# A change to a kernel

A Trainium2 kernel in raw Bass. Each change is traced through the code before it is run; then its result is given, and at the end why.

## The inputs

From the reference program:

~~~python
D_MODEL = 1024
BATCH = 1
SEQ = 512
DEPTH = 2
PLE_DIM = 256
N_EVEN = (DEPTH + 1) // 2
N_ODD = DEPTH // 2
A_WIDTH = D_MODEL // 2
A_GROUPS = 4
A_GROUP_DIM = A_WIDTH // A_GROUPS
A_CHUNK = 128
B_HEADS = 4
B_HEAD_DIM = (D_MODEL // 2) // B_HEADS
B_WIDTH = B_HEADS * B_HEAD_DIM
B_CONV = 4
B_CHUNK = 64
C_HEADS = 8
C_HEAD_DIM = D_MODEL // (2 * C_HEADS)
C_VALUE_DIM = 2 * C_HEAD_DIM
Q_BLOCK = 128
D_FF = 4 * D_MODEL
EVEN_IN = 2 * A_WIDTH + 4 * B_WIDTH + 2 * B_HEADS
NORM_EPS = 1e-6
RES_SCALE = 0.5
CHUNK = 64
CONV_DIM = D_MODEL // 2
CONV_WIDTH = 3
HG_HEADS = 4
HG_DK = 128
HG_DV = (D_MODEL // 2) // HG_HEADS
HG_FDIM = HG_HEADS * HG_DK
HG_WIDTH = HG_HEADS * HG_DV
SB_HEADS = 16
SB_HEAD_DIM = D_MODEL // SB_HEADS
SB_WIDTH = SB_HEADS * SB_HEAD_DIM
D_FF_2 = 4 * D_MODEL
N_EVEN_2 = (DEPTH + 1) // 2
N_ODD_2 = DEPTH // 2
AB_IN = 3 * CONV_DIM + 2 * HG_FDIM + 2 * HG_WIDTH
AB_MIX = CONV_DIM + HG_WIDTH
EPS = 1e-6
_drawn_inputs = setup_inputs
def setup_inputs(seed=0):
    out = dict(first_inputs(seed))
    for name, value in second_inputs(seed + 1).items():
        if name != "x":
            out[name + "_2"] = value
    return out
def setup_inputs(seed=0):
    import zlib
    import numpy as np
    out = dict(_drawn_inputs(seed))
    spreads = {}
    factors = {'gmlp_v_gain': 3.249,
     'attn_q_gain': 2.854,
     'attn_k_gain': 3.046,
     'ln_ple': 4.688,
     'norm_mix_2': 6.713,
     'norm_mlp_2': 46.01,
     'hg_norm_2': 200.0,
     'lb_logits_2': 8.0,
     'q_norm_2': 200.0,
     'k_norm_2': 200.0,
     'w_qkv_2': 8.0,
     'w_out_c_2': 8.0}
    for name, (base, spread) in spreads.items():
        noise = np.random.default_rng([zlib.crc32(name.encode()), seed]).standard_normal(out[name].shape)
        drawn = base * np.exp(spread * noise) if base else spread * noise
        out[name] = __import__('jax').numpy.asarray(drawn.astype(out[name].dtype))
    for name, factor in factors.items():
        out[name] = (out[name] * factor).astype(out[name].dtype)
    return out
~~~

## The kernel

This version passes the check below. Parts that the changes do not touch are left out, as marked.

~~~python
import math
from contextlib import ExitStack
import concourse.bass as bass
from concourse import mybir
F32 = mybir.dt.float32
F32R = mybir.dt.float32r
I32 = mybir.dt.int32
U32 = mybir.dt.uint32
ALU = mybir.AluOpType
ACT = mybir.ActivationFunctionType
AX_X = mybir.AxisListType.X
P = 128
T = 512
NT = T // P
D = 1024
ND = D // P
DFF = 4096
EPS = 1e-6
# ... lines 19 to 24 stand in the diff
        assert len(set(self.names)) == len(self.names)
    def __call__(self, name):
        assert self.names[self.n % len(self.names)] == name, (self.names[self.n % len(self.names)], name)
        self.n += 1
        return self.sem, 1
    def at(self, unit, name):
        return self.sem, unit * len(self.names) + self.names.index(name) + 1
    def before(self, unit):
        return self.sem, unit * len(self.names)
def vector_rows():
    rows, at = [], 0
    index = {}
# ... lines 37 to 44 left out
        index[name] = at
# ... lines 46 to 48 left out
def program(nc: bass.Bass, dram, out, upto="end"):
    rows, col, n_tables = vector_rows()
    ctx = ExitStack()
    with ctx:
        def sb(name, shape, dt=F32):
            return ctx.enter_context(nc.sbuf_tensor(name, shape, dt))
        def sem(name):
            return ctx.enter_context(nc.semaphore(name))
        h = sb("h", [P, ND, T])
        x_hi = sb("x_hi", [P, ND, T], F32R)
        x_lo = sb("x_lo", [P, ND, T], F32R)
        m_hi = sb("m_hi", [P, ND, T], F32R)
        m_lo = sb("m_lo", [P, ND, T], F32R)
        w_raw = sb("w_raw", [P, 4, ND, P])
        w_hi = sb("w_hi", [P, 4, ND, P], F32R)
        w_lo = sb("w_lo", [P, 4, ND, P], F32R)
        sq = sb("sq", [P, 2, T])
        rb = sb("rb", [P, 2, T])
        tt = sb("tt", [P, 3, T])
        ident = sb("ident", [P, P])
        ones = sb("ones", [P, P])
# ... lines 70 to 85 left out
        ps = [ctx.enter_context(nc.psum_tensor(f"ps{i}", [P, T], F32)) for i in range(2)]
        pair = [ctx.enter_context(nc.psum_tensor(f"pair{i}", [P, 2, T], F32)) for i in range(3)]
# ... lines 88 to 92 left out
        bank_free = [sem(f"bank_free{j}") for j in range(4)]
# ... lines 94 to 98 left out
        def done(q, j):
            return mm_done, 4 * q + j + 1
        def freed(q, j):
            return bank_free[j], q + 1
        def exp_and_ln():
            nc.scalar.preload_act_table_set("natural_log_exp_and_others")
        class Phases:
            def __init__(self, eng, me):
                self.eng, self.me, self.n = eng, me, 0
# ... lines 108 to 115 left out
        quads, n_quads = {}, 0
# ... lines 117 to 129 left out
        proj_w = {"out_e": dram["w_out_e"][0], "out_o": dram["w_out_o"][0], "out_ab": dram["w_out_ab_2"][0],
                  "out_c": dram["w_out_c_2"][0], "ple0": dram["w_ple_gate"][0], "ple1": dram["w_ple_gate"][1]}
        gates_w = sb("gates_w", [P, ND, 8])
# ... lines 133 to 138 stand in the diff
        out_sent = sem("out_sent")
# ... lines 140 to 148 left out
        eps_col = small[:, 32:33]
# ... lines 150 to 246 left out
        def mlp_stream(sp, i, quarter):
            w1, w2 = mlp_w[i]
            for n in range(16):
                q = quads[f"mlp{i}"] + 4 * quarter + n // 4
                if n < 8:
                    weight_chunk(sp, q, n % 4, w1[:, bass.ds(quarter * 1024 + n * P, P)])
# ... lines 253 to 259 stand in the diff
            return range(8 + 8 * (n - 8) // 6, 8 + 8 * (n - 7) // 6) if n < 14 else range(0)
        def ada_load_one(queue, layer, quarter, m):
            part, k = divmod(m, ND)
# ... lines 263 to 291 left out
        def dense(pe, q, j, hi, lo, rhs_ready=None, ks=range(ND), wide=False):
            if ks[0] == 0:
                pe.wait_ge(*ready(q, j))
                if j >= 2 and not wide:
                    pe.wait_ge(bank_free[j - 2], q + 1)
                elif not (isinstance(q, int) and q == 0):
                    if j < 2:
                        pe.wait_ge(bank_free[j + 2], q)
                    if wide:
                        pe.wait_ge(bank_free[j], q)
            bank = ps[j] if wide else ps[j % 2]
            for k in ks:
                if rhs_ready is not None:
                    pe.wait_ge(*rhs_ready(k))
                nc.tensor.matmul(bank[:, :], w_hi[:, j, k, :], hi[:, k, :], start=(k == 0), stop=False)
                nc.tensor.matmul(bank[:, :], w_hi[:, j, k, :], lo[:, k, :], start=False, stop=False)
# ... lines 308 to 315 stand in the diff
                    dense(pe, *second, hi, lo, ks=[k - 3], wide=wide)
# ... lines 317 to 419 left out
        def setup_vector(v):
# ... lines 421 to 476 left out
                                         1.0 - LAM_INIT, None, ALU.mult))
# ... lines 478 to 488 stand in the diff
            return sq[:, 0, :] if k == ND - 1 else ps[5 + 2 * (k % 2)][:, :]
        def norm_square(act, i, k):
# ... lines 491 to 496 stand in the diff
                v.wait_ge(*norm_dve.at(i, f"acc{k - 1}"))
            nc.vector.tensor_tensor(rb[:, 1, :], rb[:, 1, :], squares(k), ALU.add).then_inc(*norm_dve(f"acc{k}"))
# ... lines 499 to 504 stand in the diff
                              ("ln_mix_o", 0), ("ln_mlp", 8), ("ln_ple", 8)][i]
                c = col[name] + base + k
                return vt[:, c:c + 1], 0.0
# ... lines 508 to 537 stand in the diff
            v.wait_ge(*norm_act.at(i, "rstd"))
# ... lines 539 to 548 stand in the diff
            if block2_layer is None:
                return 1.0
            c = 48 * block2_layer + 24 * half + 16 + n
            return mod[:, c:c + 1]
        def add_chunk(v, q, j, n, gate, wide=False):
            v.wait_ge(*done(q, j))
            bank = ps[j] if wide else ps[j % 2]
            nc.vector.scalar_tensor_tensor(out=h[:, n, :], in0=bank[:, :], scalar=gate, in1=h[:, n, :],
                                           op0=ALU.mult, op1=ALU.add).then_inc(bank_free[j], 1)
        OUTS = ["out_e", "out_o", "out_ab", "out_c"]
# ... lines 559 to 569 stand in the diff
                    if half and n == 0:
                        pe.wait_ge(out_added, out_count(name, 0, 6))
                    if n >= 2 and n % 2 == 0:
                        pe.wait_ge(out_added, out_count(name, half, n - 2))
                    if n >= 2 and n % 2:
                        pe.wait_ge(*freed(q, j - 1))
# ... lines 576 to 584 stand in the diff
            return done(quads[name] + half, n // 2) if n % 2 else (out_done, out_count(name, half, n))
        def half_added(name, half, n):
# ... lines 587 to 598 stand in the diff
            for n in range(2, 8):
                half_part(pe, name, 1, n, range(4), mixed)
        def project_scalar(act, name, next_norm):
            if name in ("out_e", "out_o"):
                ple_loads(act, 0 if name == "out_e" else 1)
            for n in range(8):
# ... lines 605 to 638 stand in the diff
                        for m in ada_pieces_at(n):
                            ada_load_one(act, i, quarter, m)
                ada_loads(0)
                ada_loads(1)
                for n in range(8):
                    act.wait_ge(*freed(q + n // 4, n % 4))
                    if n >= 3:
# ... lines 646 to 652 stand in the diff
            if next_norm is not None:
# ... lines 654 to 660 stand in the diff
                    v.wait_ge(ada_read, slot + 1)
                for slot in range(2):
                    nc.vector.tensor_copy(small[:, 35:36], ones[:, 0:1]).then_inc(ada_turned, 1)
                    v.wait_ge(ada_turned, slot + 1)
            for u, q, quarter in mlp_quarters(v, i):
                def beside(n):
                    if with_ada(i, quarter):
                        for m in ada_pieces_at(n):
# ... lines 669 to 682 stand in the diff
# ... lines 683 to 692 left out
        p_in = take([NT, 256])
        p_t = take([2, T])
        ple_gate = take([2, T])
        ple_pe = Steps(sem("ple_pe"), ["p0", "p1"] + [f"proj{n}" for n in range(8)])
        ple_act = Steps(sem("ple_act"), ["p0", "p1"])
        ple_dve = Steps(sem("ple_dve"), [f"mul{n}" for n in range(8)] + ["add"])
        def ple_loads(act, i):
            act.dma_start(ple_w[:, :, :], dram["w_ple_proj"][i].rearrange("(k p) n -> p k n", p=P)).then_inc(ple_load, 16)
            act.dma_start(p_in[:, :, :], dram["p"][i][0].rearrange("(b p) n -> p b n", p=P)).then_inc(ple_load, 16)
        def ple_tensor(pe, i, norm_before):
            q = quads[f"ple{i}"]
            pe.wait_ge(ple_load, 32 * i + 32)
            for k in range(2):
                for b in range(NT):
                    last = nc.tensor.transpose(ps[3 + k][:, b * P:(b + 1) * P], p_in[:, b, k * P:(k + 1) * P], ident[:, :])
# ... lines 708 to 716 stand in the diff
                    pe.wait_ge(*ple_dve.at(i, f"mul{n - 2}"))
                for k in range(2):
# ... lines 719 to 745 stand in the diff
                nc.vector.tensor_tensor(tt[:, n % 3, :], ps[3 + n % 2][:, :], ple_gate[:, n % 2, :],
# ... lines 747 to 757 stand in the diff
            nc.scalar.activation(tmp, src, ACT.Ln, scale=scale, bias=eps_col).then_inc(*steps(f"{name}_ln"))
            act.wait_ge(*steps.at(unit, f"{name}_ln"))
            nc.scalar.activation(dst, tmp, ACT.Exp, scale=-0.5).then_inc(*steps(f"{name}_rs"))
# ... lines 761 to 919 left out
        BESIDE = {"s0": (0, 4), "s1": (4, 4), "a1": (8, 2), "b1": (10, 2), "a2": (12, 2), "b2": (14, 2), "a3": (16, 2),
# ... lines 921 to 1081 left out
                def taken(dst, bank, step, n=T):
                    act.wait_ge(*delta_pe.at(u, {"y": "turn"}.get(step[0], step[0]) + step[1:]))
                    nc.scalar.activation(dst, ps[bank][:, 0:n], ACT.Copy).then_inc(*delta_act(step))
# ... lines 1085 to 1130 left out
        def delta_vector(v):
# ... lines 1132 to 1213 left out
            for u in range(4):
# ... lines 1215 to 1226 left out
                nc.vector.tensor_tensor(dl_at, ps[4][:, :], dl_dtb, ALU.mult).then_inc(*delta_dve("at"))
# ... lines 1228 to 1293 left out
                else:
# ... lines 1295 to 1302 stand in the diff
                self.k_rooted = Steps(sem(f"{name}_k_root"), ["sq", "k_ln", "k_rs"])
                self.v_nat, self.q_n, self.k_n = (sem(f"{name}_{x}") for x in ("v_nat", "q_n", "k_n"))
            def chunk(self, x, w):
                n = QKV_ORDER.index((x, w))
                return quads[self.quad] + n // 4, n % 4
            def part(self, pe, x, w, ks):
                if w >= 8:
# ... lines 1310 to 1325 stand in the diff
                            (("k", u + 2, range(3, 6)), ("k", u + 2, range(6, 8))))[i][half]
# ... lines 1327 to 1345 left out
            def v_turn(self, pe, w, bank_read):
                pe.wait_ge(*freed(*self.chunk("v", w)))
                if w < 7:
# ... lines 1349 to 1367 stand in the diff
                if w >= 8:
# ... lines 1369 to 1393 left out
        at_q, at_k = [take([T]) for _ in range(2)], [take([T]) for _ in range(2)]
        at_v, at_nat = take([T]), take([T])
# ... lines 1396 to 1399 left out
        at_eyes = sb("at_eyes", [P, 2, P], F32R)
# ... lines 1401 to 1407 stand in the diff
        at_mix = Steps(sem("at_mix"), ["o_raw", "o_sq", "o_ln", "o_rs"])
        at_o_t, at_o_hi, at_o_lo = sem("at_o_t"), sem("at_o_hi"), sem("at_o_lo")
# ... lines 1410 to 1414 left out
        def attn_tensor(pe):
# ... lines 1416 to 1441 left out
                last.then_inc(at_pv, 1)
# ... lines 1443 to 1449 stand in the diff
            f.part(pe, "q", 1, range(3, 8))
# ... lines 1451 to 1475 left out
        def attn_scalar(act):
# ... lines 1477 to 1491 left out
            def o_root(u, bank):
                act.wait_ge(at_o_summed, u + 1)
# ... lines 1494 to 1500 stand in the diff
            f.k_root(act, 0, ps[7])
# ... lines 1502 to 1505 left out
            for g in range(N_ITEMS):
# ... lines 1507 to 1520 left out
                nc.scalar.activation(at_w[:, 0:b + 1, b * P:(b + 1) * P],
                                     pair[g % 3][:, 0, 0:n].rearrange("p (k t) -> p k t", t=P), ACT.Copy).then_inc(at_kept, 1)
# ... lines 1523 to 1529 stand in the diff
            o_root(7, ps[6])
            o_high(7)
        def attn_vector(v):
# ... lines 1533 to 1555 left out
            def turned_o(u):
                v.wait_ge(*at_mix.at(u, "o_rs"))
                nc.vector.scalar_tensor_tensor(out=tt[:, 0, :], in0=at_o, scalar=sub_gain, in1=at_rb, op0=ALU.mult,
# ... lines 1559 to 1569 stand in the diff
                u, i, b, n = item(g)
# ... lines 1571 to 1575 left out
                nc.vector.tensor_scalar(p0, p0, at_col(g, "inv")[:, 0:1], None, ALU.mult).then_inc(*at_share("p0"))
# ... lines 1577 to 1583 stand in the diff
                if i == 1 and u:
                    turned_o(u - 1)
                if i == 1 and u < 7:
# ... lines 1587 to 1592 stand in the diff
        st_q, st_k = [take([T]) for _ in range(2)], [take([T]) for _ in range(2)]
        st_v, st_nat = take([T]), take([T])
# ... lines 1595 to 1601 stand in the diff
        st_item = Steps(sem("st_item"), ["sp", "sum", "lb", "lw"])
# ... lines 1603 to 1663 left out
        def stick_scalar(act):
# ... lines 1665 to 1688 left out
            for g in range(N_ITEMS):
# ... lines 1690 to 1704 left out
# ... lines 1705 to 1712 stand in the diff
        def stick_vector(v):
# ... lines 1714 to 1721 left out
            for g in range(N_ITEMS):
# ... lines 1723 to 1729 left out
                for r in range(2):
# ... lines 1731 to 1736 stand in the diff
# ... lines 1737 to 1741 left out
# ... lines 1742 to 1747 stand in the diff
# ... lines 1748 to 1778 left out
        HGRN_BESIDE = [(0, 6), (6, 4), (10, 6), (16, 4), (20, 4), (24, 4), (28, 4)]
# ... lines 1780 to 2109 left out
        def norm(i):
            return (lambda e: norm_tensor(e, i), lambda e: norm_scalar(e, i), lambda e: norm_vector(e, i))
        def project(name, next_norm, mixed, layer2=None):
# ... lines 2113 to 2123 stand in the diff
        if has("gmlp"):
            plan += [("", norm(0)), ("loose", (gmlp_tensor, gmlp_scalar, gmlp_vector))]
        if has("delta"):
            plan += [("loose", (delta_tensor, delta_scalar, delta_vector))]
# ... lines 2128 to 2144 stand in the diff
            plan += [("loose", project("out_ab", 7, mixed_by(hout_dve, 4), 0))]
# ... lines 2146 to 2148 left out
            plan += [("loose", norm(8)), ("loose", (stick_tensor, stick_scalar, stick_vector))]
# ... lines 2150 to 2232 left out
~~~

## The check

Each version is built for the chip and then run in the instruction-level simulator with its race detector on. The run must end, and the outputs must be finite and agree with the reference within bounds. A version can fail by a data race, a semaphore race, a deadlock, NaN or inf, wrong values, a read of memory that it has not written, or a refusal by the build. The simulator fills memory that was never written with NaN and refuses most reads of bytes that still belong to an earlier tile.

## Change 1, to the kernel above

~~~diff
--- before.py
+++ after.py
@@ -19,6 +19,7 @@
 BIG = 1e34
 LAM_INIT = 0.8 - 0.6 * math.exp(-0.3)
 LEVELS = 7
+LAST_QUARTER = "last"
 class Steps:
     def __init__(self, sem, names):
         self.sem, self.names, self.n = sem, list(names), 0
@@ -133,6 +134,7 @@
         gates_hi = sb("gates_hi", [P, ND, 8], F32R)
         gates_lo = sb("gates_lo", [P, ND, 8], F32R)
         gates_b = sb("gates_b", [P, 8])
+        rs = sb("rs", [P, T])
         x_load, small_load, iota_done = sem("x_load"), sem("small_load"), sem("iota_done")
         ple_load = sem("ple_load")
         ada_load = [sem(f"ada_load{i}") for i in range(4)]
@@ -253,7 +255,7 @@
                 else:
                     weight_chunk(sp, q, n % 4, w2[bass.ds(quarter * 1024, 1024), (n - 8) * P:(n - 7) * P])
         def with_ada(i, quarter):
-            return i < 2 and not isinstance(quarter, int)
+            return i < 2 and quarter is not LAST_QUARTER
         def ada_pieces_at(n):
             if n < 8:
                 return range(n, n + 1)
@@ -308,8 +310,10 @@
                 last = nc.tensor.matmul(bank[:, :], w_lo[:, j, k, :], hi[:, k, :], start=False, stop=(k == ND - 1))
             if ks[-1] == ND - 1:
                 last.then_inc(mm_done, 1)
-        def dense_pair(pe, first, second, hi, lo, rhs_ready, wide=False):
+        def dense_pair(pe, first, second, hi, lo, rhs_ready, wide=False, within=None):
             for k in range(ND + 3):
+                if k == 5 and within in RAW_INTO:
+                    norm_tensor(pe, within)
                 if k < ND:
                     dense(pe, *first, hi, lo, rhs_ready, ks=[k], wide=wide)
                 if k >= 3:
@@ -478,11 +482,18 @@
             link(nc.vector.tensor_copy(gates_hi[:, :, :], gates_w[:, :, :]))
             link(nc.vector.tensor_tensor(gates_lo[:, :, :], gates_w[:, :, :], gates_hi[:, :, :].bitcast(F32), ALU.subtract))
         norm_pe = Steps(sem("norm_pe"), ["sum"])
-        norm_act = Steps(sem("norm_act"), [f"sq{k}" for k in range(ND)] + ["ln", "rstd"] + [f"hi{k}" for k in range(ND)])
-        norm_dve = Steps(sem("norm_dve"), [f"acc{k}" for k in range(1, ND - 1)] + ["t0", "t1"]
-                         + sum(([f"lo{k}", f"t{k + 2}"] for k in range(6)), []) + ["lo6", "lo7"])
+        norm_act = Steps(sem("norm_act"), [f"sq{k}" for k in range(ND)] + ["ln", "rstd"])
+        norm_dve = Steps(sem("norm_dve"), [f"acc{k}" for k in range(1, ND - 1)])
+        full_act = Steps(sem("full_act"), [f"hi{k}" for k in range(ND)])
+        full_dve = Steps(sem("full_dve"), ["t0", "t1"] + sum(([f"lo{k}", f"t{k + 2}"] for k in range(6)), []) + ["lo6", "lo7"])
+        raw_hi, raw_lo = sem("raw_hi"), sem("raw_lo")
+        X, M = (x_hi, x_lo), (m_hi, m_lo)
+        RAW_INTO = {1: X, 2: X, 3: M, 4: M, 5: M}
+        FULL = [0, 6, 7, 8, 9]
         def normed(i):
-            return lambda k: norm_dve.at(i, f"lo{k}")
+            if i in RAW_INTO:
+                return lambda k: (raw_lo, ND * (i - 1) + k + 1)
+            return lambda k: full_dve.at(FULL.index(i), f"lo{k}")
         def squares(k):
             if k == 0:
                 return rb[:, 1, :]
@@ -491,6 +502,16 @@
             if k >= 2:
                 act.wait_ge(*norm_dve.at(i, f"acc{max(k - 2, 1)}"))
             nc.scalar.activation(squares(k), h[:, k, :], ACT.Square).then_inc(*norm_act(f"sq{k}"))
+            if i in RAW_INTO:
+                nc.scalar.activation(RAW_INTO[i][0][:, k, :], h[:, k, :], ACT.Identity, scale=norm_gain(i, k)[0]
+                                     ).then_inc(raw_hi, 1)
+        def raw_low(v, i, k):
+            if i in RAW_INTO:
+                hi, lo = RAW_INTO[i]
+                v.wait_ge(raw_hi, ND * (i - 1) + k + 1)
+                nc.vector.scalar_tensor_tensor(out=lo[:, k, :], in0=h[:, k, :], scalar=norm_gain(i, k)[0],
+                                               in1=hi[:, k, :].bitcast(F32), op0=ALU.mult, op1=ALU.subtract
+                                               ).then_inc(raw_lo, 1)
         def norm_add(v, i, k):
             v.wait_ge(*norm_act.at(i, f"sq{k}"))
             if k >= 2:
@@ -499,6 +520,10 @@
         def norm_add_behind(v, i, k):
             if k >= 2:
                 norm_add(v, i, k - 1)
+            if k >= 1:
+                raw_low(v, i, k - 1)
+            if k == ND - 1:
+                raw_low(v, i, k)
         def norm_gain(i, k):
             if i < 6:
                 name, base = [("ln_mix_e", 0), ("ln_mlp", 0), ("ln_ple", 0),
@@ -508,30 +533,36 @@
             n = i - 6
             s = 24 * n + k
             return mod_gain[:, 8 * n + k:8 * n + k + 1], mod[:, s:s + 1]
+        def norm_bank(i):
+            return ps[4] if i in (1, 4) else ps[2]
         def norm_tensor(pe, i):
             pe.wait_ge(*norm_dve.at(i, "acc6"))
-            nc.tensor.matmul(ps[2][:, :], ones[:, :], rb[:, 1, :], start=True, stop=False)
+            nc.tensor.matmul(norm_bank(i)[:, :], ones[:, :], rb[:, 1, :], start=True, stop=False)
             pe.wait_ge(*norm_act.at(i, "sq7"))
-            nc.tensor.matmul(ps[2][:, :], ones[:, :], sq[:, 0, :], start=False, stop=True).then_inc(*norm_pe("sum"))
+            nc.tensor.matmul(norm_bank(i)[:, :], ones[:, :], sq[:, 0, :], start=False, stop=True).then_inc(*norm_pe("sum"))
+        def norm_root(act, i):
+            act.wait_ge(*norm_pe.at(i, "sum"))
+            nc.scalar.activation(rb[:, 1, :], norm_bank(i)[:, :], ACT.Ln, scale=1.0 / D, bias=eps_col
+                                 ).then_inc(*norm_act("ln"))
+            act.wait_ge(*norm_act.at(i, "ln"))
+            nc.scalar.activation(rs[:, :], rb[:, 1, :], ACT.Exp, scale=-0.5).then_inc(*norm_act("rstd"))
         def norm_scalar(act, i):
             if i == 0:
                 for k in range(ND):
                     norm_square(act, i, k)
-            act.wait_ge(*norm_pe.at(i, "sum"))
-            nc.scalar.activation(rb[:, 1, :], ps[2][:, :], ACT.Ln, scale=1.0 / D, bias=eps_col).then_inc(*norm_act("ln"))
-            act.wait_ge(*norm_act.at(i, "ln"))
-            nc.scalar.activation(rb[:, 0, :], rb[:, 1, :], ACT.Exp, scale=-0.5).then_inc(*norm_act("rstd"))
+            norm_root(act, i)
             for k in range(ND):
-                act.wait_ge(*norm_dve.at(i, f"t{k}"))
+                act.wait_ge(*full_dve.at(FULL.index(i), f"t{k}"))
                 nc.scalar.activation(x_hi[:, k, :], tt[:, k % 3, :], ACT.Identity,
-                                     bias=norm_gain(i, k)[1]).then_inc(*norm_act(f"hi{k}"))
+                                     bias=norm_gain(i, k)[1]).then_inc(*full_act(f"hi{k}"))
         def norm_vector(v, i):
+            f = FULL.index(i)
             def full(k):
                 gain, _ = norm_gain(i, k)
                 if k >= 3:
-                    v.wait_ge(*norm_dve.at(i, f"lo{k - 3}"))
-                nc.vector.scalar_tensor_tensor(out=tt[:, k % 3, :], in0=h[:, k, :], scalar=gain, in1=rb[:, 0, :],
-                                               op0=ALU.mult, op1=ALU.mult).then_inc(*norm_dve(f"t{k}"))
+                    v.wait_ge(*full_dve.at(f, f"lo{k - 3}"))
+                nc.vector.scalar_tensor_tensor(out=tt[:, k % 3, :], in0=h[:, k, :], scalar=gain, in1=rs[:, :],
+                                               op0=ALU.mult, op1=ALU.mult).then_inc(*full_dve(f"t{k}"))
             if i == 0:
                 for k in range(1, ND - 1):
                     norm_add(v, i, k)
@@ -539,10 +570,10 @@
             full(0)
             full(1)
             for k in range(ND):
-                v.wait_ge(*norm_act.at(i, f"hi{k}"))
+                v.wait_ge(*full_act.at(f, f"hi{k}"))
                 nc.vector.scalar_tensor_tensor(out=x_lo[:, k, :], in0=tt[:, k % 3, :], scalar=norm_gain(i, k)[1],
                                                in1=x_hi[:, k, :].bitcast(F32), op0=ALU.add,
-                                               op1=ALU.subtract).then_inc(*norm_dve(f"lo{k}"))
+                                               op1=ALU.subtract).then_inc(*full_dve(f"lo{k}"))
                 if k + 2 < ND:
                     full(k + 2)
         def gate_col(block2_layer, half, n):
@@ -559,11 +590,20 @@
         out_done, out_added = sem("out_done"), sem("out_added")
         def out_count(name, half, n):
             return 4 * (2 * OUTS.index(name) + half) + n // 2 + 1
+        def in_bank_0(name, half):
+            return half == 0 and name in ("out_o", "out_c")
+        def half_bank(name, half, n):
+            return ps[0] if in_bank_0(name, half) else ps[n % 2]
         def half_part(pe, name, half, n, places, mixed=None):
             q, j = quads[name] + half, n // 2
+            bank = half_bank(name, half, n)
+            hi, lo = X if name == "out_o" else M
             for k in places:
                 if k == 0:
                     pe.wait_ge(*ready(q, j))
+                if k == 0 and in_bank_0(name, half):
+                    pe.wait_ge(*(half_added(name, half, n - 1) if n else freed(q - 1, 3)))
+                elif k == 0:
                     if n < 2:
                         pe.wait_ge(*freed(q - 1, 2))
                         pe.wait_ge(*freed(q - 1, 3))
@@ -576,9 +616,9 @@
                 if mixed is not None:
                     pe.wait_ge(*mixed(4 * half + k))
                 at, x = 2 * k + n % 2, 4 * half + k
-                nc.tensor.matmul(ps[n % 2][:, :], w_hi[:, j, at, :], m_hi[:, x, :], start=(k == 0), stop=False)
-                nc.tensor.matmul(ps[n % 2][:, :], w_hi[:, j, at, :], m_lo[:, x, :], start=False, stop=False)
-                last = nc.tensor.matmul(ps[n % 2][:, :], w_lo[:, j, at, :], m_hi[:, x, :], start=False, stop=(k == 3))
+                nc.tensor.matmul(bank[:, :], w_hi[:, j, at, :], hi[:, x, :], start=(k == 0), stop=False)
+                nc.tensor.matmul(bank[:, :], w_hi[:, j, at, :], lo[:, x, :], start=False, stop=False)
+                last = nc.tensor.matmul(bank[:, :], w_lo[:, j, at, :], hi[:, x, :], start=False, stop=(k == 3))
             if places[-1] == 3:
                 last.then_inc(mm_done if n % 2 else out_done, 1)
         def half_done(name, half, n):
@@ -587,12 +627,10 @@
             return freed(quads[name] + half, n // 2) if n % 2 else (out_added, out_count(name, half, n))
         def add_half(v, name, half, n, gate):
             v.wait_ge(*half_done(name, half, n))
-            nc.vector.scalar_tensor_tensor(out=h[:, n, :], in0=ps[n % 2][:, :], scalar=gate, in1=h[:, n, :],
-                                           op0=ALU.mult, op1=ALU.add).then_inc(bank_free[n // 2] if n % 2 else out_added, 1)
+            nc.vector.scalar_tensor_tensor(out=h[:, n, :], in0=half_bank(name, half, n)[:, :], scalar=gate,
+                                           in1=h[:, n, :], op0=ALU.mult, op1=ALU.add
+                                           ).then_inc(bank_free[n // 2] if n % 2 else out_added, 1)
         def project_tensor(pe, name, mixed):
-            if name not in ("out_e", "out_ab"):
-                for n in range(8):
-                    half_part(pe, name, 0, n, range(4), mixed)
             for k in range(4):
                 for n in range(2):
                     half_part(pe, name, 1, n, [k], mixed)
@@ -605,34 +643,40 @@
                 act.wait_ge(*half_added(name, 1, n))
                 norm_square(act, next_norm, n)
         def project_vector(v, name, layer2, next_norm):
-            if name not in ("out_e", "out_ab"):
-                for n in range(8):
-                    add_half(v, name, 0, n, gate_col(layer2, 0, n))
             for n in range(8):
                 add_half(v, name, 1, n, gate_col(layer2, 0, n))
                 norm_add_behind(v, next_norm, n)
         mlp_act = Steps(sem("mlp_act"), sum(([f"square{n}", f"hi{n}"] for n in range(8)), []))
         mlp_dve = Steps(sem("mlp_dve"), [f"lo{n}" for n in range(8)])
         relu = sq
-        def mlp_quarters(eng, i):
+        def mlp_tiles(i):
+            return (M, X) if i == 1 else (X, M)
+        def mlp_quarters(eng, i, first_apart=False):
             q, u = quads[f"mlp{i}"], 4 * i
-            with eng.Fori(0, 3) as quarter:
+            if first_apart:
+                yield u, q, 0
+            with eng.Fori(int(first_apart), 3) as quarter:
                 yield u + quarter, q + 4 * quarter, quarter
-            yield u + 3, q + 12, 3
+            yield u + 3, q + 12, LAST_QUARTER
         def is_last(quarter):
-            return isinstance(quarter, int)
+            return quarter is LAST_QUARTER
         def mlp_tensor(pe, i, norm_before):
-            for u, q, quarter in mlp_quarters(pe, i):
-                dense_pair(pe, (q, 0), (q, 1), x_hi, x_lo, normed(norm_before), wide=True)
+            inner, mid = mlp_tiles(i)
+            for u, q, quarter in mlp_quarters(pe, i, i < 2):
+                dense_pair(pe, (q, 0), (q, 1), *inner, normed(norm_before), wide=True,
+                           within=norm_before if isinstance(quarter, int) else None)
                 for n in range(2, 8):
-                    dense(pe, q + n // 4, n % 4, x_hi, x_lo, wide=True)
-                dense_pair(pe, (q + 2, 0), (q + 2, 1), m_hi, m_lo, lambda k: mlp_dve.at(u, f"lo{k}"), wide=True)
+                    dense(pe, q + n // 4, n % 4, *inner, wide=True)
+                dense_pair(pe, (q + 2, 0), (q + 2, 1), *mid, lambda k: mlp_dve.at(u, f"lo{k}"), wide=True)
                 for n in range(1, 8):
                     if n > 1:
-                        dense(pe, q + 2 + n // 4, n % 4, m_hi, m_lo, wide=True)
+                        dense(pe, q + 2 + n // 4, n % 4, *mid, wide=True)
                     if with_ada(i, quarter) and n in (1, 6):
                         ada_sum(pe, i, quarter, n // 4)
-        def mlp_scalar(act, i, next_norm):
+        def mlp_scalar(act, i, norm_before, next_norm):
+            mid_hi, _ = mlp_tiles(i)[1]
+            if norm_before in RAW_INTO:
+                norm_root(act, norm_before)
             for u, q, quarter in mlp_quarters(act, i):
                 def ada_loads(n):
                     if with_ada(i, quarter):
@@ -646,7 +690,7 @@
                         act.wait_ge(*mlp_dve.at(u, f"lo{n - 3}"))
                     nc.scalar.activation(tt[:, n % 3, :], relu[:, n % 2, :], ACT.Square).then_inc(*mlp_act(f"square{n}"))
                     act.wait_ge(*mlp_act.at(u, f"square{n}"))
-                    nc.scalar.activation(m_hi[:, n, :], tt[:, n % 3, :], ACT.Copy).then_inc(*mlp_act(f"hi{n}"))
+                    nc.scalar.activation(mid_hi[:, n, :], tt[:, n % 3, :], ACT.Copy).then_inc(*mlp_act(f"hi{n}"))
                     ada_loads(n + 2)
                 for n in range(10, 14):
                     ada_loads(n)
@@ -654,7 +698,10 @@
                 for n in range(8):
                     act.wait_ge(*freed(q + 2 + n // 4, n % 4))
                     norm_square(act, next_norm, n)
-        def mlp_vector(v, i, layer2, next_norm):
+        def mlp_vector(v, i, layer2, norm_before, next_norm):
+            mid_hi, mid_lo = mlp_tiles(i)[1]
+            if norm_before in RAW_INTO:
+                v.wait_ge(*norm_act.at(norm_before, "rstd"))
             if i == 0:
                 for slot in range(4):
                     nc.vector.tensor_copy(small[:, 35:36], ones[:, 0:1]).then_inc(ada_read, 1)
@@ -669,14 +716,18 @@
                             ada_product(v, i, quarter, m)
                 def rest(n):
                     v.wait_ge(*mlp_act.at(u, f"hi{n}"))
-                    nc.vector.tensor_tensor(m_lo[:, n, :], tt[:, n % 3, :], m_hi[:, n, :].bitcast(F32),
+                    nc.vector.tensor_tensor(mid_lo[:, n, :], tt[:, n % 3, :], mid_hi[:, n, :].bitcast(F32),
                                             ALU.subtract).then_inc(*mlp_dve(f"lo{n}"))
                 for n in range(8):
                     v.wait_ge(*done(q + n // 4, n % 4))
                     if n >= 2:
                         v.wait_ge(*mlp_act.at(u, f"square{n - 2}"))
-                    nc.vector.tensor_scalar(relu[:, n % 2, :], ps[n % 4][:, :], 0.0, None, ALU.max
-                                            ).then_inc(bank_free[n % 4], 1)
+                    if norm_before in RAW_INTO:
+                        nc.vector.scalar_tensor_tensor(out=relu[:, n % 2, :], in0=ps[n % 4][:, :], scalar=0.0, in1=rs[:, :],
+                                                       op0=ALU.max, op1=ALU.mult).then_inc(bank_free[n % 4], 1)
+                    else:
+                        nc.vector.tensor_scalar(relu[:, n % 2, :], ps[n % 4][:, :], 0.0, None, ALU.max
+                                                ).then_inc(bank_free[n % 4], 1)
                     if n:
                         rest(n - 1)
                     beside(n)
@@ -708,9 +759,9 @@
                 last.then_inc(*ple_pe(f"p{k}"))
             for n in range(8):
                 if n == 0:
-                    dense_pair(pe, (q, 0), (q, 1), x_hi, x_lo, normed(norm_before))
+                    dense_pair(pe, (q, 0), (q, 1), *RAW_INTO[norm_before], normed(norm_before), within=norm_before)
                 elif n > 1:
-                    dense(pe, q + n // 4, n % 4, x_hi, x_lo)
+                    dense(pe, q + n // 4, n % 4, *RAW_INTO[norm_before])
                 if n < 2:
                     pe.wait_ge(*ple_act.at(i, "p1"))
                 else:
@@ -719,27 +770,34 @@
                     last = nc.tensor.matmul(ps[3 + n % 2][:, :], ple_w[:, k, n * P:(n + 1) * P], p_t[:, k, :],
                                             start=(k == 0), stop=(k == 1))
                 last.then_inc(*ple_pe(f"proj{n}"))
-        def ple_scalar(act, i, next_norm):
-            q = quads[f"ple{i}"]
+        def ple_scalar(act, i, norm_before, next_norm):
             for k in range(2):
                 act.wait_ge(*ple_pe.at(i, f"p{k}"))
                 nc.scalar.activation(p_t[:, k, :], ps[3 + k][:, :], ACT.Copy).then_inc(*ple_act(f"p{k}"))
+            norm_root(act, norm_before)
+            q = quads[f"ple{i}"]
             for n in range(8):
-                act.wait_ge(*done(q + n // 4, n % 4))
-                if n >= 2:
-                    act.wait_ge(*ple_dve.at(i, f"mul{n - 2}"))
-                nc.scalar.activation(ple_gate[:, n % 2, :], ps[n % 2][:, :], ACT.Sigmoid).then_inc(bank_free[n % 4], 1)
+                act.wait_ge(*freed(q + n // 4, n % 4))
+                nc.scalar.activation(ple_gate[:, n % 2, :], ple_gate[:, n % 2, :], ACT.Sigmoid).then_inc(ple_open, 1)
                 if n >= 2:
                     act.wait_ge(ple_add, 8 * i + n - 1)
                     norm_square(act, next_norm, n - 2)
-            exp_and_ln()
             for n in (6, 7):
                 act.wait_ge(ple_add, 8 * i + n + 1)
                 norm_square(act, next_norm, n)
-        def ple_vector(v, i, next_norm):
+            exp_and_ln()
+        def ple_vector(v, i, norm_before, next_norm):
             q = quads[f"ple{i}"]
+            def logits(n):
+                v.wait_ge(*done(q + n // 4, n % 4))
+                nc.vector.tensor_tensor(ple_gate[:, n % 2, :], ps[n % 2][:, :], rs[:, :], ALU.mult
+                                        ).then_inc(bank_free[n % 4], 1)
+            v.wait_ge(*norm_act.at(norm_before, "rstd"))
+            logits(0)
             for n in range(8):
-                v.wait_ge(*freed(q + n // 4, n % 4))
+                if n < 7:
+                    logits(n + 1)
+                v.wait_ge(ple_open, 8 * i + n + 1)
                 v.wait_ge(*ple_pe.at(i, f"proj{n}"))
                 if n >= 3:
                     v.wait_ge(ple_add, 8 * i + n - 2)
@@ -747,11 +805,12 @@
                                         ALU.mult).then_inc(*ple_dve(f"mul{n}"))
                 v.wait_ge(*ple_dve.at(i, f"mul{n}"))
                 nc.vector.tensor_tensor(h[:, n, :], h[:, n, :], tt[:, n % 3, :], ALU.add).then_inc(ple_add, 1)
-                if n < 7:
-                    if n >= 3:
-                        norm_add(v, next_norm, n - 2)
-            for k in (5, 6):
-                norm_add(v, next_norm, k)
+                if n >= 2:
+                    norm_add(v, next_norm, n - 1)
+                if n >= 1:
+                    raw_low(v, next_norm, n - 1)
+            raw_low(v, next_norm, 7)
+        ple_open = sem("ple_open")
         ple_dve.names.remove("add")
         ple_add = sem("ple_add")
         def rsqrt(act, steps, unit, name, src, dst, tmp, scale):
@@ -1295,8 +1354,14 @@
                     add_half(v, "out_e", 0, 7, 1.0)
             gated(3)
             rest(3)
+        OUT_BESIDE = {(6, 2): ([(0, range(0, 2))], [(0, range(2, 4))]), (6, 3): ([(1, range(0, 2))], [(1, range(2, 4))]),
+                      (7, 0): ([(2, range(4))], [(3, range(4))]), (7, 1): ([(4, range(0, 2))], [(4, range(2, 4))]),
+                      (7, 2): ([(5, range(0, 2))], [(5, range(2, 4))]), (7, 3): ([(6, range(4))], [(7, range(4))])}
+        def out_ends(u, i, place):
+            return [n for n, ks in OUT_BESIDE.get((u, i), ([], []))[place] if ks[-1] == 3]
         class Front:
-            def __init__(self, name, q, k, v, nat):
+            def __init__(self, name, out, tiles, q, k, v, nat):
+                self.out, self.tiles, self.raw = out, tiles, name == "attn"
                 self.quad, self.q, self.k, self.v, self.nat = name, q, k, v, nat
                 self.q_summed, self.k_summed, self.v_turned = (sem(f"{name}_{x}") for x in ("q_sum", "k_sum", "v_turn"))
                 self.q_rooted = Steps(sem(f"{name}_q_root"), ["sq", "q_ln", "q_rs"])
@@ -1310,16 +1375,23 @@
                     return
                 n = QKV_ORDER.index((x, w))
                 q, j = self.chunk(x, w)
+                hi, lo = self.tiles
                 if ks[0] == 0:
                     pe.wait_ge(*ready(q, j))
                     pe.wait_ge(*freed(*self.chunk(*QKV_ORDER[n - 1 if n > 2 else 0])))
                 for k in ks:
-                    nc.tensor.matmul(ps[0][:, :], w_hi[:, j, k, :], x_hi[:, k, :], start=(k == 0), stop=False)
-                    nc.tensor.matmul(ps[0][:, :], w_hi[:, j, k, :], x_lo[:, k, :], start=False, stop=False)
-                    last = nc.tensor.matmul(ps[0][:, :], w_lo[:, j, k, :], x_hi[:, k, :], start=False, stop=(k == ND - 1))
+                    nc.tensor.matmul(ps[0][:, :], w_hi[:, j, k, :], hi[:, k, :], start=(k == 0), stop=False)
+                    nc.tensor.matmul(ps[0][:, :], w_hi[:, j, k, :], lo[:, k, :], start=False, stop=False)
+                    last = nc.tensor.matmul(ps[0][:, :], w_lo[:, j, k, :], hi[:, k, :], start=False, stop=(k == ND - 1))
                 if ks[-1] == ND - 1:
                     last.then_inc(mm_done, 1)
             def parts(self, pe, u, i, half):
+                if (u, i) in OUT_BESIDE:
+                    for n, ks in OUT_BESIDE[u, i][half]:
+                        half_part(pe, self.out, 0, n, ks)
+                    return
+                if (u, i) == (6, 1):
+                    return self.part(pe, "v", 7, range(4 * half, 4 * half + 4))
                 x, w, ks = ((("v", u, range(0, 4)), ("v", u, range(4, 8))),
                             (("q", u + 2, range(0, 3)), ("q", u + 2, range(3, 6))),
                             (("q", u + 2, range(6, 8)), ("k", u + 2, range(0, 3))),
@@ -1349,19 +1421,29 @@
                     pe.wait_ge(*self.k_rooted.at(w + 1, "k_ln"))
                 else:
                     pe.wait_ge(*bank_read)
+                v = self.v if w < 7 else sq[:, 0, :]
                 for b in range(NT):
-                    last = nc.tensor.transpose(ps[1][:, b * P:(b + 1) * P], self.v[:, b * P:(b + 1) * P], ident[:, :])
+                    last = nc.tensor.transpose(ps[1][:, b * P:(b + 1) * P], v[:, b * P:(b + 1) * P], ident[:, :])
                 last.then_inc(self.v_turned, 1)
             def taken(self, act, x, w, buf):
                 q, j = self.chunk(x, w)
                 act.wait_ge(*done(q, j))
                 bank = ps[1] if (x, w) == ("k", 0) else ps[0]
                 nc.scalar.activation(buf, bank[:, :], ACT.Copy).then_inc(bank_free[j % 4], 1)
+            def rooted(self, v, x, w):
+                if w >= 8:
+                    return
+                q, j = self.chunk(x, w)
+                v.wait_ge(*done(q, j))
+                bank = ps[1] if (x, w) == ("k", 0) else ps[0]
+                buf = {"q": self.q[w % 2], "k": self.k[w % 2], "v": self.v if w < 7 else sq[:, 0, :]}[x]
+                nc.vector.tensor_tensor(buf, bank[:, :], rs[:, :], ALU.mult).then_inc(bank_free[j % 4], 1)
             def squared(self, act, x, w):
                 if w >= 8:
                     return
                 buf, root, c = (self.q[w % 2], self.q_rooted, 0) if x == "q" else (self.k[w % 2], self.k_rooted, 1)
-                self.taken(act, x, w, buf)
+                if not self.raw:
+                    self.taken(act, x, w, buf)
                 act.wait_ge(*freed(*self.chunk(x, w)))
                 nc.scalar.activation(sq[:, c, :], buf, ACT.Square).then_inc(*root("sq"))
             def q_root(self, act, w, bank):
@@ -1401,7 +1483,7 @@
         at_eye = [at_eyes[:, i, :] for i in range(2)]
         at_small = take([4 * 8])
         bias_made = sem("bias_made")
-        at_front = Front("attn", at_q, at_k, at_v, at_nat)
+        at_front = Front("attn", "out_o", M, at_q, at_k, at_v, at_nat)
         at_z, at_turn, at_pv, at_o_summed = sem("at_z"), sem("at_turn"), sem("at_pv"), sem("at_o_sum")
         at_max, at_exp, at_kept, at_eyed = sem("at_max"), sem("at_exp"), sem("at_kept"), sem("at_eyed")
         at_share = Steps(sem("at_share"), ["inv", "lam", "p0", "diff"])
@@ -1443,7 +1525,7 @@
             def o_sum(u, bank):
                 pe.wait_ge(*at_mix.at(u, "o_sq"))
                 nc.tensor.matmul(bank[:, :], ones[:, :], at_sq, start=True, stop=True).then_inc(at_o_summed, 1)
-            dense_pair(pe, f.chunk("q", 0), f.chunk("k", 0), x_hi, x_lo, normed(3))
+            dense_pair(pe, f.chunk("q", 0), f.chunk("k", 0), *M, normed(3), within=3)
             f.part(pe, "q", 1, range(0, 3))
             f.q_sum(pe, 0, ps[6])
             f.k_sum(pe, 0, ps[7])
@@ -1494,7 +1576,8 @@
                 rsqrt(act, at_mix, u, "o", bank[:, :], at_rb, at_ln, 1.0 / P)
             def o_high(u):
                 act.wait_ge(at_o_t, u + 1)
-                nc.scalar.activation(m_hi[:, u, :], tt[:, 0, :], ACT.Copy).then_inc(at_o_hi, 1)
+                nc.scalar.activation(x_hi[:, u, :], tt[:, 0, :], ACT.Copy).then_inc(at_o_hi, 1)
+            norm_root(act, 3)
             f.squared(act, "q", 0)
             f.squared(act, "k", 0)
             f.q_root(act, 0, ps[6])
@@ -1523,7 +1606,6 @@
                 if i == 0:
                     if u:
                         o_root(u - 1, ps[1])
-                    f.taken(act, "v", u, at_v)
                 if i == 3:
                     f.squared(act, "k", u + 2)
             raw(7)
@@ -1559,11 +1641,15 @@
                                                op1=ALU.mult).then_inc(at_o_t, 1)
             def rest(u):
                 v.wait_ge(at_o_hi, u + 1)
-                nc.vector.tensor_tensor(m_lo[:, u, :], tt[:, 0, :], m_hi[:, u, :].bitcast(F32), ALU.subtract
+                nc.vector.tensor_tensor(x_lo[:, u, :], tt[:, 0, :], x_hi[:, u, :].bitcast(F32), ALU.subtract
                                         ).then_inc(at_o_lo, 1)
             eye(0)
+            v.wait_ge(*norm_act.at(3, "rstd"))
+            f.rooted(v, "q", 0)
+            f.rooted(v, "k", 0)
             f.q_normal(v, 0, q_gain_o)
             f.k_normal(v, 0, k_gain)
+            f.rooted(v, "q", 1)
             maxima(0)
             maxima(1)
             for g in range(N_ITEMS):
@@ -1577,7 +1663,19 @@
                 v.wait_ge(*at_share.at(g, "p0"))
                 nc.vector.scalar_tensor_tensor(out=p0, in0=p1, scalar=at_col(g, "lam")[:, 1:2], in1=p0, op0=ALU.mult,
                                                op1=ALU.add).then_inc(*at_share("diff"))
+                for n_out in out_ends(u, i, 0):
+                    add_half(v, "out_o", 0, n_out, 1.0)
+                if g == 0:
+                    f.rooted(v, "k", 1)
+                if i == 2:
+                    f.rooted(v, "q", u + 2)
                 maxima(g + 2)
+                if i == 0 and u < 7:
+                    f.rooted(v, "v", u)
+                if (u, i) == (6, 1):
+                    f.rooted(v, "v", 7)
+                if i == 3:
+                    f.rooted(v, "k", u + 2)
                 if i == 0 and u < 7:
                     f.q_normal(v, u + 1, q_gain_o)
                     eye(u + 1)
@@ -1587,6 +1685,8 @@
                     f.k_normal(v, u + 1, k_gain)
                 if i == 2 and u:
                     rest(u - 1)
+                for n_out in out_ends(u, i, 1):
+                    add_half(v, "out_o", 0, n_out, 1.0)
             turned_o(7)
             rest(7)
         arena_at[0] = 0
@@ -1595,7 +1695,7 @@
         st_log = [take([2, T]) for _ in range(3)]
         st_sp, st_sum = take([2, T]), take([2, T])
         st_w = take([2 * NT, T]).rearrange("p (r k) t -> p r k t", r=2)
-        st_front = Front("stick", st_q, st_k, st_v, st_nat)
+        st_front = Front("stick", "out_c", X, st_q, st_k, st_v, st_nat)
         st_z, st_turn, st_pv = sem("st_z"), sem("st_turn"), sem("st_pv")
         st_soft = Steps(sem("st_soft"), ["abs", "exp", "ln"])
         st_weight, st_kept, st_hi = sem("st_weight"), sem("st_kept"), sem("st_hi")
@@ -1705,8 +1805,10 @@
                 nc.scalar.activation(st_w[:, :, 0:b + 1, b * P:(b + 1) * P],
                                      pair[g % 3][:, :, 0:n].rearrange("p r (k t) -> p r k t", t=P), ACT.Copy
                                      ).then_inc(st_kept, 1)
-                if i == 0:
+                if i == 0 and u < 7:
                     f.taken(act, "v", u, st_v)
+                if (u, i) == (6, 1):
+                    f.taken(act, "v", 7, sq[:, 0, :])
                 if i == 3:
                     f.squared(act, "k", u + 2)
             mixed(7)
@@ -1731,6 +1833,8 @@
                     back = st_sp[:, r, 0:n][:, ::-1]
                     last = nc.vector.tensor_tensor_scan(st_sum[:, r, 0:n][:, ::-1], back, back, 0.0, ALU.add, ALU.max)
                 last.then_inc(*st_item("sum"))
+                for n_out in out_ends(*divmod(g - 1, NT), 1):
+                    add_half(v, "out_c", 0, n_out, gate_col(1, 0, n_out))
                 if i == 1 and u:
                     rest(u - 1)
                 if i == 1 and u < 7:
@@ -1742,6 +1846,9 @@
                 v.wait_ge(*st_item.at(g, "lb"))
                 nc.vector.tensor_tensor(buf[:, :, 0:n - 1], buf[:, :, 0:n - 1], total[:, :, 1:n], ALU.subtract
                                         ).then_inc(*st_item("lw"))
+                for n_out in out_ends(u, i, 0):
+                    add_half(v, "out_c", 0, n_out, gate_col(1, 0, n_out))
+            add_half(v, "out_c", 0, 7, gate_col(1, 0, 7))
             rest(7)
         arena_at[0] = 0
         hg_qs, hg_ks, hg_bs, hg_gs, hg_scs = take([2, T]), take([2, T]), take([2, T]), take([2, T]), take([2, T])
@@ -2113,11 +2220,11 @@
             return (lambda e: project_tensor(e, name, mixed), lambda e: project_scalar(e, name, next_norm),
                     lambda e: project_vector(e, name, layer2, next_norm))
         def mlp(i, norm_before, next_norm, layer2=None):
-            return (lambda e: mlp_tensor(e, i, norm_before), lambda e: mlp_scalar(e, i, next_norm),
-                    lambda e: mlp_vector(e, i, layer2, next_norm))
+            return (lambda e: mlp_tensor(e, i, norm_before), lambda e: mlp_scalar(e, i, norm_before, next_norm),
+                    lambda e: mlp_vector(e, i, layer2, norm_before, next_norm))
         def ple(i, norm_before, next_norm):
-            return (lambda e: ple_tensor(e, i, norm_before), lambda e: ple_scalar(e, i, next_norm),
-                    lambda e: ple_vector(e, i, next_norm))
+            return (lambda e: ple_tensor(e, i, norm_before), lambda e: ple_scalar(e, i, norm_before, next_norm),
+                    lambda e: ple_vector(e, i, norm_before, next_norm))
         def mixed_by(steps, first):
             return lambda k: steps.at(max(k - first, 0), "o_lo")
         plan = [("", (setup_tensor, setup_scalar, setup_vector))]
@@ -2128,17 +2235,17 @@
         if has("out_e"):
             plan += [("loose", project("out_e", 1, mixed_by(delta_out_dve, 4)))]
         if has("mlp0"):
-            plan += [("loose", norm(1)), ("loose", mlp(0, 1, 2))]
+            plan += [("loose", mlp(0, 1, 2))]
         if has("ple0"):
-            plan += [("loose", norm(2)), ("loose", ple(0, 2, 3))]
+            plan += [("loose", ple(0, 2, 3))]
         if has("attn"):
-            plan += [("loose", norm(3)), ("loose", (attn_tensor, attn_scalar, attn_vector))]
+            plan += [("loose", (attn_tensor, attn_scalar, attn_vector))]
         if has("out_o"):
             plan += [("loose", project("out_o", 4, lambda k: (at_o_lo, k + 1)))]
         if has("mlp1"):
-            plan += [("loose", norm(4)), ("loose", mlp(1, 4, 5))]
+            plan += [("loose", mlp(1, 4, 5))]
         if has("ple1"):
-            plan += [("loose", norm(5)), ("loose", ple(1, 5, 6))]
+            plan += [("loose", ple(1, 5, 6))]
         if has("conv"):
             plan += [("loose", norm(6)), ("loose", (hgrn_tensor, hgrn_scalar, hgrn_vector))]
         if has("out_ab"):
~~~

### Trace

1. The diff, in order.
- `LAST_QUARTER`, `rs = sb("rs", [P, T])`: a new marker and a 2 KiB per partition buffer. `with_ada` now tests `is not LAST_QUARTER`.
- `dense_pair(..., within=None)`: runs `norm_tensor` at k == 5 when asked.
- `norm_act`, `norm_dve` shortened; `full_act`, `full_dve`, `raw_hi`, `raw_lo` are new. `RAW_INTO` maps norms 1 and 2 to X and norms 3 to 5 to M.
- `norm_square` also writes gain*h into the hi tile; `raw_low` writes the lo tile.
- `norm_bank` is ps[4] for norms 1 and 4, else ps[2]; `norm_root` writes `rs`.
- `half_part`, `add_half`: X for out_o, ps[0] for half 0 of out_o and out_c; half 0 moves into attn and stick through `OUT_BESIDE`.
- mlp: X and M swap for i == 1, a first quarter apart for i < 2, relu times `rs`.
- ple: logits times `rs` on Vector, sigmoid in place, `ple_open`.
- `Front`: `rooted`, v of unit 7 in `sq[:, 0, :]`, outputs of attn into X.
- plan: phases `norm(1)` to `norm(5)` removed.

2. Scaling. Does moving the root past the matmul keep the values? `op0=ALU.max, op1=ALU.mult` with scalar 0.0 gives max(z, 0)*rs, and rs is positive, so this equals relu(z*rs). For ple, `ps[n % 2] * rs` comes before the sigmoid. For attn, `rooted` multiplies q, k and v. `rs` is constant down the partitions because `ones` sums over them, and it varies along tokens, the free axis of these banks. The values agree.

3. Raw tile counts. Norm 1 spans raw counts 1 to 8, norm 2 9 to 16, norm 5 33 to 40: `ND * (i - 1) + k + 1`. `norm_add_behind` at n = 0 does nothing; at n = 1 it calls `raw_low(0)`; at n = 7, `norm_add(6)`, `raw_low(6)` and `raw_low(7)`. Eight increments per norm. In `ple_vector`, n = 1..7 gives raw 0..6, then 7; `norm_add` runs 1..6. These counts close.

4. FULL order. `[0, 6, 7, 8, 9]` gives unit 0 for norm 0 and 1 for norm 6, matching the `full_*` step order. `norm_act` and `norm_dve` still advance in every norm, since each raw norm calls `norm_root` once: in mlp_scalar, in ple_scalar or in the attn code.

5. rb and sq reuse in mlp0. `relu` is `sq`, and square 7 of the preceding norm lies in `sq[:, 0, :]`, read by the second `norm_tensor` matmul. Vector starts the mlp with `v.wait_ge(*norm_act.at(norm_before, "rstd"))`, which comes after `norm_pe` "sum". The first relu write is therefore ordered after that read.

6. The waits that went with each removed phase. The old plan ran `norm(2)` before `ple(0, 2, 3)`. Its `norm_tensor` had PE execute `pe.wait_ge(*norm_dve.at(i, "acc6"))` and `pe.wait_ge(*norm_act.at(i, "sq7"))`. Square 7 on Scalar is issued only after `act.wait_ge(*freed(q + 2 + n // 4, n % 4))` with n = 7, so PE knew that Vector had finished with ps[0] to ps[3] of the last mlp quarter. Those waits now sit in `dense_pair` at k == 5. Which PE instructions run before that point?

7. End of mlp0 on PE. In the last quarter q stands for `quads["mlp0"] + 12`. The last work is `dense(pe, q + 2 + n // 4, n % 4, *mid, wide=True)` with n = 7: chunk (q + 3, 3). In `dense`, `bank = ps[j] if wide else ps[j % 2]`, so it writes ps[3]. The final matmul increments `mm_done` to 4*(q + 3) + 4. `with_ada(0, LAST_QUARTER)` is false, so no `ada_sum` follows. Vector then reads the bank through the shape of `add_chunk`: wait `done(q, j)`, `in0=bank[:, :]`, increment `bank_free[3]`. The calling line is left out, but the Scalar wait on `freed(q + 3, 3)` shows that such a consumer exists and that its increment marks the bank free.

8. Start of ple0 on PE. The lines in order are `pe.wait_ge(ple_load, 32 * i + 32)`, then for k = 0 and b = 0..3 `nc.tensor.transpose(ps[3 + k][:, b * P:(b + 1) * P], ...)`. The first destination is ps[3]. `ple_load` reaches 32 from the two DMAs issued in `project_scalar` for out_e, before mlp0; it carries nothing about Vector's work in mlp0. `norm_tensor` with its waits comes later, inside `dense_pair` at n == 0. In program order PE therefore does the matmul into ps[3], then the transposes into ps[3], with no wait on `freed(q + 3, 3)`, `acc6` or `sq7` between them.

9. Does something else order the pair? PE's earlier waits in that quarter are bank waits and operand waits for chunks up to n = 7 itself. For j = 3, wide, PE waits on `bank_free[3]` at count q + 3, which covers the previous user of ps[3], not this one. Vector can start its read only after `mm_done` rises, at the completion of PE's last matmul, and the transpose is next in PE's queue. The PSUM page of the Trainium skill states that two engines on one bank and quadrant at once collide, with no arbitration in hardware. Per that page matmuls land in issue order, which orders PE against itself only.

10. Could the phase driver order it? `Phases` is left out. The old and the new plan both mark this boundary "loose", and phases carry their own bank waits: `half_part` waits on `freed(q - 1, 2)` and `freed(q - 1, 3)` for n < 2, and `dense` waits on `bank_free[j]` at q for a previous phase's chunk. Such waits would be idle if "loose" were a barrier. The printed lines give no order for the pair.

11. Is the overlap only possible? The read of ps[3] holds chunk 7 of h's update, and the PE transposes are ready at once, since `ple_load` was met long before. On any schedule nothing orders the accesses, so the race detector has an unordered read and write on one bank. The data could also be wrong, where p's transpose replaces the sum before Vector has read it.

12. The same place at ple1. mlp1 ends with ps[3] for n = 7, and `ple_load` waits for 64, met by loads issued in out_o. The same gap occurs a second time.

13. The attn boundary. PE begins with `dense_pair` on ps[0] and ps[1], where `dense` waits on `bank_free[j + 2]` at q; ple's chunks (q - 1, 2) and (q - 1, 3) are released by `logits`, which reads ps[0] and ps[1]. This boundary keeps its order.

14. ple's gates. `logits(n + 1)` overwrites the gate slot of n - 1 after `ple_open` 8*i + n was awaited in the previous trip, and after the `mul{n-1}` wait. Scalar's sigmoid waits on `freed`. No fault. Tile swap: mlp1 reads M as input and writes X as middle; norm 5 refills M only after chunks of the second half, when PE has left the first half. Ordered.

15. Weighing. Values, counts and tile swaps hold. The ps[3] transpose at the head of ple0 lost the wait that the removed `norm(2)` supplied, and it lies on the path of every run. The forecast is a data race on PSUM bank ps[3] between PE's transposes and Vector's last mlp0 add; a hidden barrier in `Phases` is the one thing that could save it.

Verdict before the run: it fails with a data race (chance of passing: 10 in 100).

### Result

The version failed with a data race.

~~~text
PsumBankConflict: PSUM bank conflict (core 0): PE WRITE(ps0) and the earlier DVE READ(ps0) both use PSUM bank 0, partitions 0-31, and nothing orders them: the earlier instruction is DVE instruction #389 and engine PE is only synchronized with DVE instructions through #386.
Prior Instruction I-16220 : DVE TensorScalarPtr wait:S[out_done]>=8 out=[dt.float32@h_set+3072:[[4096, 128], [1, 512]]] in=[dt.float32@ps0_set:[[512, 128], [1, 512]], 1, dt.float32@h_set+3072:[[4096, 128], [1, 512]]] op0=AluOpType.mult reverse0=False op1=AluOpType.add reverse1=False apply_transpose=False is_tensor_scalar_addr=False is_scalar_tensor_tensor=True is_tensor_tensor_scan=False negate_second_output=False  update:S[out_added]++1
Current Instruction I-2949 :  PE Matmult wait:S[raw_lo]>=1 out=[dt.float32@ps0_set:[[512, 128], [1, 512]]] in=[dt.float32r@x_hi_set:[[4096, 128], [1, 512]], dt.float32r@w_hi_set:[[4096, 128], [1, 128]]] start_tensor_calc=True stop_tensor_calc=False tile_size=(128, 128) tile_position=(0, 0) 
Prior Instruction Traceback:
  File
~~~

## Trying a fix

The prior instruction is Vector's `add_half` of out_e, half 1, n = 6: `out_done` 4*(0+1)+3+1 = 8, h offset 6*512 = 3072. The current one is PE's first mlp0 matmul, waiting on `raw_lo` 1. For chunk (q, 0), `dense` waits on `bank_free[2]` and `bank_free[0]` at q, which cover adds 5 and 1. Add 5 is #386; `acc4`, `raw_low(4)` and add 6 follow, ending at #389. Even adds increment `out_added`, which nothing here awaits. Removing phase `norm(1)` took `acc6` from before this matmul. PE must await `out_added` for n = 6, just before mlp0 and, likewise, mlp1. The same slip stands in ple0 and ple1: step 8's transposes enter ps[3] before `bank_free[3]` shows the last mlp add. The message's traceback is cut.

~~~diff
--- before.py
+++ after.py
@@ -663,4 +663,6 @@
         def mlp_tensor(pe, i, norm_before):
             inner, mid = mlp_tiles(i)
+            if norm_before in RAW_INTO:
+                pe.wait_ge(out_added, out_count("out_e" if i == 0 else "out_o", 1, 6))
             for u, q, quarter in mlp_quarters(pe, i, i < 2):
                 dense_pair(pe, (q, 0), (q, 1), *inner, normed(norm_before), wide=True,
@@ -754,4 +756,5 @@
             q = quads[f"ple{i}"]
             pe.wait_ge(ple_load, 32 * i + 32)
+            pe.wait_ge(*freed(q - 1, 3))
             for k in range(2):
                 for b in range(NT):
~~~

The counts are 8 for out_e and 16 for out_o, both reached without any mlp work, so no cycle arises. `freed(q - 1, 3)` covers the last read of ps[3], likely by the quad just before ple. The waits add no space and no increments. The main risk is another fault hidden behind the first, in attn or stick, where the moved half projections meet left-out loops. Chance of passing: 57 in 100.

The patched version passed the check.

The pass confirms the ps[0] cause for mlp0; no run tested the mlp1 or ple waits alone, and the patched version was not run on a chip. The patch cures the fault. It holds mlp's first matmul, which already waited for add 5, until add 6 is done too. Count 16 does come after mlp0's work; no cycle arises because neither count needs the mlp that waits for it. The ple wait rests on left-out lines.

## Why change 1 failed

A PSUM bank used by two engines on the same 32-partition quadrant needs an order between the uses; the rule is the message's. Before the change, "acc6" followed square 6, which waits on `half_added`, and so supplied it.

On a chip the harm is real where timing lets the two meet: the PSUM page of the Trainium skill gives error 1004 and wrong read data. PE's n = 7 matmuls in between may keep the two apart (not run).

The trace in hindsight. The outcome was foretold by a wrong cause: the reported pair is on ps[0] at the head of mlp0, not on ps[3] at ple0. Step 6 held the right method, listing the waits lost with a removed phase, but applied it to `norm(2)`, and steps 12 and 13 looked at the ple1 and attn boundaries; the boundaries of `norm(1)` and `norm(4)`, into mlp0 and mlp1, were not tried. Step 4's reason fits `norm_act` alone: `norm_dve` advances in `norm_add`, so its conclusion stands. Step 15's forecast names a pair that the run did not report: "a data race on PSUM bank ps[3] between PE's transposes and Vector's last mlp0 add".

The ps[3] gap follows from the printed lines if the left-out ones are as steps 7 and 10 take them, though no run reported it. The patched version closes it with `pe.wait_ge(*freed(q - 1, 3))`. The first result does show that the "loose" boundary from out_e to mlp0 gave this pair no order.

To carry over. When a phase between two users of a PSUM bank is removed, take every such boundary and check that some wait of the next user, direct or through other engines, comes after the last use by another engine; here even chunks signalled `out_added` while the writer waited on `bank_free`.
